# A change to a kernel

A Trainium2 kernel in raw Bass. Each change is traced through the code before it is run; then its result is given, and at the end why.

## The inputs

From the reference program:

~~~python
D_MODEL = 1024
BATCH = 1
SEQ = 1024
DEPTH = 1
DEC_BATCH = 8
DEC_SEQ = 8
PAST_LEN = 8192
PAGE_SIZE = 128
D_MIX = D_MODEL
D_A = D_MIX // 2
D_B = D_MIX - D_A
HEAD_DIM = 128
N_HEADS_A = D_A // HEAD_DIM
CONV_W = 4
CHUNK = 64
POOL_WINDOWS = (2, 4, 8, 16)
N_POOL_GROUPS = len(POOL_WINDOWS)
POOL_GROUP_DIM = D_B // N_POOL_GROUPS
POOL_BUF = max(POOL_WINDOWS) - 1
N_EXPERT_GROUPS = 4
EXPERTS_PER_GROUP = 8
TOP_K_FINE = 2
D_EXPERT = D_MODEL // 4
ALPHA = (2.0 * DEPTH) ** 0.25
BETA_INIT = (8.0 * DEPTH) ** -0.25
LN_EPS = 1e-5
RMS_EPS = 1e-6
L2_EPS = 1e-6
COL_Q = 0
COL_K = D_A
COL_V = 2 * D_A
COL_Z = 3 * D_A
COL_B = 4 * D_A
COL_A = 4 * D_A + N_HEADS_A
COL_P = 4 * D_A + 2 * N_HEADS_A
D_IN_PROJ = COL_P + D_B
kernel_name = "hymba_gdn_pool_hiermoe_deepnorm_step"
_drawn_inputs = setup_inputs
def setup_inputs(seed: int = 0) -> dict:
    key = jax.random.key(seed)
    ks = jax.random.split(key, 24)
    nrm = lambda k, s, sc: jax.random.normal(k, s, jnp.float32) * sc
    G, E = N_EXPERT_GROUPS, EXPERTS_PER_GROUP
    dt = jnp.exp(jax.random.uniform(ks[6], (DEPTH, N_HEADS_A), minval=math.log(1e-3), maxval=math.log(1e-1)))
    return {
        "x_prompt": nrm(ks[0], (BATCH, SEQ, D_MODEL), 1.0),
        "x_sample": nrm(ks[1], (DEC_BATCH, DEC_SEQ, D_MODEL), 1.0),
        "state_delta": nrm(ks[2], (DEPTH, DEC_BATCH, N_HEADS_A, HEAD_DIM, HEAD_DIM), 0.5),
        "state_conv": nrm(ks[3], (DEPTH, DEC_BATCH, CONV_W - 1, 3 * D_A), 1.0),
        "state_pool": nrm(ks[4], (DEPTH, DEC_BATCH, POOL_BUF, D_B), 1.0),
        "w_in": nrm(ks[5], (DEPTH, D_MODEL, D_IN_PROJ), D_MODEL ** -0.5),
        "conv_w": nrm(ks[7], (DEPTH, CONV_W, 3 * D_A), CONV_W ** -0.5),
        "a_log": jnp.log(jax.random.uniform(ks[8], (DEPTH, N_HEADS_A), minval=1.0, maxval=16.0)),
        "dt_bias": dt + jnp.log(-jnp.expm1(-dt)),
        "gdn_norm_w": 1.0 + nrm(ks[9], (DEPTH, HEAD_DIM), 0.02),
        "pool_w": nrm(ks[10], (DEPTH, N_POOL_GROUPS, POOL_GROUP_DIM, POOL_GROUP_DIM), POOL_GROUP_DIM ** -0.5),
        "pool_scale": 1.0 + nrm(ks[11], (DEPTH, D_B), 0.02),
        "w_out": nrm(ks[12], (DEPTH, D_MIX, D_MODEL), BETA_INIT * D_MIX ** -0.5),
        "ln1_g": 1.0 + nrm(ks[13], (DEPTH, D_MODEL), 0.02),
        "ln1_b": nrm(ks[14], (DEPTH, D_MODEL), 0.02),
        "w_rg": nrm(ks[15], (DEPTH, D_MODEL, G), D_MODEL ** -0.5),
        "b_rg": nrm(ks[16], (DEPTH, G), 0.01),
        "w_re": nrm(ks[17], (DEPTH, D_MODEL, G * E), D_MODEL ** -0.5),
        "b_re": nrm(ks[18], (DEPTH, G * E), 0.01),
        "w_gate": nrm(ks[19], (DEPTH, G, E, D_MODEL, D_EXPERT), D_MODEL ** -0.5),
        "w_up": nrm(ks[20], (DEPTH, G, E, D_MODEL, D_EXPERT), D_MODEL ** -0.5),
        "w_down": nrm(ks[21], (DEPTH, G, E, D_EXPERT, D_MODEL), BETA_INIT * D_EXPERT ** -0.5),
        "ln2_g": 1.0 + nrm(ks[22], (DEPTH, D_MODEL), 0.02),
        "ln2_b": nrm(ks[23], (DEPTH, D_MODEL), 0.02),
    }
def setup_inputs(seed=0):
    import zlib
    import numpy as np
    out = dict(_drawn_inputs(seed))
    spreads = {}
    factors = {'gdn_norm_w': 19.269,
     'pool_scale': 22.415,
     'b_rg': 20.809,
     'b_re': 15.648,
     'ln2_g': 22.529,
     'ln2_b': 23.184}
    for name, (base, spread) in spreads.items():
        noise = np.random.default_rng([zlib.crc32(name.encode()), seed]).standard_normal(out[name].shape)
        drawn = base * np.exp(spread * noise) if base else spread * noise
        out[name] = __import__('jax').numpy.asarray(drawn.astype(out[name].dtype))
    for name, factor in factors.items():
        out[name] = (out[name] * factor).astype(out[name].dtype)
    return out
~~~

## The kernel

This version passes the check below. Parts that the changes do not touch are left out, as marked.

~~~python
from contextlib import ExitStack
import numpy as np
import concourse.bass as bass
from concourse import mybir
from concourse.bass import ds
F32 = mybir.dt.float32
I32 = mybir.dt.int32
ALU = mybir.AluOpType
ACT = mybir.ActivationFunctionType
AX = mybir.AxisListType
P = 128
D = 1024
KT = D // P
SEQ = 1024
NSEQ, DSEQ = 8, 8
NS = NSEQ * DSEQ
T = SEQ + NS
PT = SEQ // P
NT = PT + 1
TP = NT * P
# ... lines 21 to 25 left out
PC = 384
NCONV = 3 * DA // P
G = 4
# ... lines 29 to 32 left out
EPG = 8
NE = G * EPG
FE = 256
# ... lines 36 to 44 left out
SLOTS = TP
NLIST = NE + 1
CAP = 96
MAXOV = 24
GROUP = 4
# ... lines 50 to 58 stand in the diff
CFLAT = CRAW - CH
PSEG = PH + DSEQ
PAIRS = NCONV // 2
# ... lines 62 to 68 left out
def constants():
# ... lines 70 to 72 left out
    same = (seq_r == seq_c) & (row < NS) & (col < NS)
    parts = {
# ... lines 75 to 86 left out
    parts["i8"] = (row % DSEQ == np.arange(DSEQ)[None, :]) & (row < NS)
    parts["s8"] = (row % DSEQ < np.arange(DSEQ)[None, :]) & (row < NS)
    parts["seqmask"] = (seq_r == np.arange(NSEQ)[None, :]) & (row < NS)
    rc = np.zeros((G, PH))
    for g in range(G):
        rc[g] = 1.0 / np.minimum(np.arange(PH) + 1, 2 << g)
    parts["rc"] = np.broadcast_to(rc.reshape(1, -1), (P, G * PH))
    parts["w4"] = np.broadcast_to(G - np.arange(G)[None, :], (P, G))
# ... lines 95 to 102 stand in the diff
    parts["rank"] = np.broadcast_to(np.arange(MAXOV)[None, :], (P, MAXOV))
    at, cols = 0, []
    for name, a in parts.items():
        a = np.broadcast_to(a, (P, a.shape[1])).astype(np.float32)
        CONST[name] = (at, a.shape[1])
        at += a.shape[1]
        cols.append(a)
    return np.ascontiguousarray(np.concatenate(cols, axis=1))
def empty_lists():
    lists = np.zeros((NLIST * SLOTS, 4), np.int32)
    lists[:, 0:2] = SKIP
    return lists
def build(nc, cst_d, empty_d, xt_d, wcol_d, small_d, x_d, xs_d, sdelta_d, sconv_d, spool_d, w_in_d, conv_w_d, a_log_d, dt_d, gnw_d, pool_w_d,
          pscale_d, w_out_d, ln1g_d, ln1b_d, wrg_d, brg_d, wre_d, bre_d, wgu_d, wdn_d, ln2g_d, ln2b_d,
          yp_o, ys_o, dp_o, dsm_o, tails_o, old_o, yb_d, h_d, y2_d, tab_d, xc_d, xct_d, a32_d, a8_d, xt8_d, gt_d):
    pe, dve, act, pool, sp = nc.tensor, nc.vector, nc.scalar, nc.gpsimd, nc.sync
    whole = ExitStack()
    def sb(name, shape, dt=F32, ctx=whole):
        return ctx.enter_context(nc.sbuf_tensor(name, shape, dt))
    def pb(name, shape, ctx):
        return ctx.enter_context(nc.psum_tensor(name, shape, F32))
    def phase(stack):
        mine = []
        def sem(name):
            mine.append(nc.alloc_semaphore(name))
            return mine[-1]
        def give_back():
            nc.clear_and_free_semaphores(mine)
# ... lines 131 to 133 left out
    def bc(ap, n):
        return ap.unsqueeze(len(ap.shape)).broadcast_to(tuple(ap.shape) + (n,))
    def mid(ap, n):
        return ap.unsqueeze(1).broadcast_to((ap.shape[0], n) + tuple(ap.shape[1:]))
# ... lines 138 to 144 left out
    with whole:
        nconst = sum(n for _, n in CONST.values())
        cst = sb("cst", [P, nconst])
        def C(name):
            at, n = CONST[name]
            return cst[:, at:at + n]
# ... lines 151 to 160 left out
        half = sb("half", [P, NT * H])
# ... lines 162 to 165 left out
        base = sb("base", [P, NE])
        GU, DN = KT * 2 * FE, FE // P * D
        NA, ND, EARLY = 3, 2, 2
        space = sb("space", [P, 4 * GU + NA * DN])
# ... lines 170 to 173 left out
        kept = phase(whole)
# ... lines 175 to 179 left out
        with ExitStack() as c1:
# ... lines 181 to 289 left out
            with nc.Block() as block:
                @block.sync
                def _(e):
# ... lines 293 to 720 left out
                def _(e):
                    chain = [0]
                    def link(ins):
                        chain[0] += 1
                        ins.then_inc(gch, 1)
                        e.wait_ge(gch, chain[0])
                    def convolve_one(i, par):
# ... lines 728 to 738 left out
                        for j in range(CW):
                            w = ccol[:, c, NSEQ * CH + j:NSEQ * CH + j + 1]
                            out = cv[:, 0:CFLAT]
                            if j == 0:
                                ins = dve.tensor_scalar(out, raw_of(i, par)[:, 0:CFLAT], w, None, ALU.mult)
                            else:
                                ins = dve.scalar_tensor_tensor(out=out, in0=raw_of(i, par)[:, j:CFLAT + j],
# ... lines 746 to 813 left out
                        link(dve.tensor_tensor(sq8, bank, mid(C("same")[0:NS, 0:NS], H), ALU.mult))
# ... lines 815 to 873 left out
                    dve.scalar_tensor_tensor(out=g1[:, :, :], in0=gdec[:, :, :], scalar=2.0, in1=g2[:, :, :],
                                             op0=ALU.mult, op1=ALU.subtract).then_inc(ba_ready, 1)
# ... lines 876 to 910 left out
                    def plink(ins):
                        chain2[0] += 1
                        ins.then_inc(poolc, 1)
                        e.wait_ge(poolc, chain2[0])
                    for g in range(G):
# ... lines 916 to 922 left out
                        src, bufs = ub[par], [psA, psB]
                        for lv in range(g + 1):
# ... lines 925 to 927 left out
                            src = dst
# ... lines 929 to 940 left out
                            eliminate(a8[:, :, :], r8[:, :, :], u8[:, :, :], DSEQ, 0, DSEQ - 1)
                            finish_inverse()
# ... lines 943 to 948 stand in the diff
            return ap.rearrange("p (c d) -> p c d", d=D)
        hres = rows_of[:, 0:NT * D].rearrange("p (t d) -> p t d", d=D)
        wgu_e = [gu_of(rows_of[:, k * GU:(k + 1) * GU]) for k in range(EARLY)]
        wgu_a = [gu_of(rows_of[:, NT * D:NT * D + GU])] + [gu_of(space[:, k * GU:(k + 1) * GU]) for k in (2, 1)]
        wgu_s = [gu_of(space[:, k * GU:(k + 1) * GU]) for k in (0, 3)]
        wdn_a = [dn_of(space[:, 4 * GU + k * DN:4 * GU + (k + 1) * DN]) for k in range(NA)]
        wdn_s = [dn_of(gates_of[:, k * DN:(k + 1) * DN]) for k in range(ND)]
        lst = sb("lst", [P, NPASS + 1, 4], I32, ctx=weights)
# ... lines 957 to 964 stand in the diff
        def load_picked(n, m=P):
# ... lines 966 to 972 stand in the diff
        def gather_rows(q):
            pool.indirect_dma_start(xg[q % 2][:, :], None, h_d, bass.IndirectOffsetOnAxis(ap=lst[:, q, 1:2], axis=0),
                                    bounds_check=TP - 1, oob_is_err=False).then_inc(gathered[q % 2], 16)
        gu_e_in = [kept(f"gu_e_in{k}") for k in range(EARLY)]
        gu_a_in, dn_a_in = ([kept(f"{n}{i}") for i in range(NA)] for n in ("gu_a_in", "dn_a_in"))
        gu_s_in, dn_s_in = ([kept(f"{n}{i}") for i in range(ND)] for n in ("gu_s_in", "dn_s_in"))
        def gu_rows(expert):
            return wgu_d[ds(expert, 1)].rearrange("a p k f -> (a p) k f")
# ... lines 981 to 1003 stand in the diff
                taken[0] += n
                return space[:, taken[0] - n:taken[0]]
            def mat():
                return part(H * P).rearrange("p (h d) -> p h d", d=P)
            wout = part(2 * H * D).rearrange("p (k n) -> p k n", n=D)
            lng, lnb = part(D), part(D)
            part(ROOM - 2 * H * D - 2 * D)
            kd, qk, ybt, vs = ([mat(), mat()] for _ in range(4))
            kq = [part(2 * H * P).rearrange("p (h d) -> p h d", d=P) for _ in range(2)]
            rhs, grow, egr, dT, aT, X, XT, Y, st, vn, on = (mat() for _ in range(11))
# ... lines 1014 to 1096 left out
            with nc.Block() as block:
                @block.sync
                def _(e):
                    def load_yb(n):
                        sp.dma_start(ybt[n % 2], yb_d[:, :, at(n)].rearrange("g p t -> p g t")).then_inc(yb_in[n % 2], 16)
                    sp.dma_start(wblk[1], gate_columns(3)).then_inc(z_in[1], 16)
                    sp.dma_start(grow_of(0).rearrange("p h t -> p (h t)"), decays(0)).then_inc(grow_in, 16)
                    sp.dma_start(grow_of(1).rearrange("p h t -> p (h t)"), decays(1)).then_inc(grow1_in, 16)
                    sp.dma_start(xt8[:, :, :].rearrange("p h i -> p (h i)"), xt8_d).then_inc(x8_in, 16)
                    for hh in range(H):
                        sp.dma_start(st_s[hh], sdelta_d[0, :, hh].rearrange("s d e -> d s e")).then_inc(sst_in, 16)
                    sp.dma_start(xct.rearrange("p n i -> p (n i)"), xct_d).then_inc(xc_in, 16)
                    sp.dma_start(xc.rearrange("p n i -> p (n i)"), xc_d).then_inc(xc_in, 16)
# ... lines 1110 to 1112 left out
                    sp.dma_start(wout, w_out_d[0].rearrange("(k p) n -> p k n", p=P)).then_inc(wo_in, 16)
# ... lines 1114 to 1116 left out
                    def step(p, i, a, r):
# ... lines 1118 to 1131 left out
                        if a == SAMPLE:
                            e.wait_ge(ds_done, H)
                            sp.dma_start(xt[0:NS, :], xs_d.rearrange("s t d -> (s t) d")).then_inc(xt_in, 16)
# ... lines 1135 to 1138 left out
                        if a == LAST:
                            e.wait_ge(st_ready, NT)
                            sp.dma_start(dp_o[0, 0].rearrange("h d e -> d h e"), st).then_inc(delta_out, 16)
# ... lines 1142 to 1150 left out
                        elif r is not None:
                            e.wait_ge(norm_ready, r + 1)
                            sp.dma_start(xt[:, :], x_d[0, at(r + 1), :]).then_inc(xt_in, 16)
                            e.wait_ge(h_ready, r + 1)
                            sp.dma_start(h_d[at(r), :], h[:, :]).then_inc(h_out, 16)
# ... lines 1156 to 1160 left out
                def _(e):
                    def scatter(r):
                        for k in range(2):
                            e.wait_ge(slot_ready, r + 1)
                            pool.indirect_dma_start(tab_d, bass.IndirectOffsetOnAxis(
                                ap=sloti[:, k, ORDER[r]:ORDER[r] + 1], axis=0), entry[:, k, ORDER[r], :], None,
                                bounds_check=NLIST * SLOTS - 1, oob_is_err=False).then_inc(listed, 16)
                    def step(p, i, a, r):
# ... lines 1169 to 1173 left out
                        if p == 2:
                            e.wait_ge(z_done, 2)
                            e.dma_start(lng[:, :], ln1g_d.broadcast_to((P, D))).then_inc(ln_in, 16)
                            e.dma_start(lnb[:, :], ln1b_d.broadcast_to((P, D))).then_inc(ln_in, 16)
# ... lines 1178 to 1216 left out
                def _(e):
# ... lines 1218 to 1221 left out
                    def mix(a, *ks):
                        for k in ks:
                            src, kk = (ybt[a % 2], k - H) if k >= H else (yaT, k)
# ... lines 1225 to 1470 left out
                def _(e):
                    chain = [0]
                    def link(ins):
                        chain[0] += 1
                        ins.then_inc(rt, 1)
                        e.wait_ge(rt, chain[0])
# ... lines 1477 to 1582 left out
                    dve.tensor_copy(base[:, :], C("slot0"))
# ... lines 1584 to 1587 left out
                    def step(p, i, a, r):
# ... lines 1589 to 1596 left out
                        if a is not None:
                            e.wait_ge(ks_done, a + 1)
                            dve.tensor_tensor(rhs[0:m], vs[a % 2][0:m], heads(b[3])[0:m], ALU.subtract).then_inc(rhs_ready, 1)
# ... lines 1600 to 1607 left out
                        if whole_tile:
                            e.wait_ge(xc_in, 32)
                            dve.tensor_tensor(spread(X), expand(xc, i), block_mask(), ALU.mult).then_inc(x_ready, 1)
# ... lines 1611 to 1652 left out
                        if whole_tile:
# ... lines 1654 to 1656 left out
                            dve.tensor_tensor(X[:, :, :], X[:, :, :], heads(b[1]), ALU.subtract).then_inc(x64_ready, 1)
# ... lines 1658 to 1700 left out
                        if r is not None:
# ... lines 1702 to 1711 left out
                            dve.tensor_tensor(logits[:, :], b[1][:, 0:G + NE], brt[:, :], ALU.add).then_inc(lg_ready, 1)
# ... lines 1713 to 1719 left out
        with ExitStack() as c4:
            pr = range(2)
            def two(name, shape, dt=F32):
                return [sb(f"{name}{k}", shape, dt, ctx=c4) for k in pr]
            olst = sb("olst", [P, 4], I32, ctx=c4)
            xgT = two("xgT", [P, KT, P])
            sg, ac, acT = two("sg", [P, FE]), two("ac", [P, FE]), two("acT", [P, FE // P, P])
            yo = two("yo", [P, D])
            spare = sb("spare4", [P, 2], ctx=c4)
# ... lines 1729 to 1734 stand in the diff
            carried, hres_in = S("carried"), S("hres_in")
            wgu_o = gu_of(rows_of[:, 0:GU])
            wdn_o = dn_of(rows_of[:, GU:GU + DN])
            xg_o, yo_o, xgT_o = (rows_of[:, GU + DN + k * D:GU + DN + (k + 1) * D] for k in range(3))
# ... lines 1739 to 1745 stand in the diff
            ac_ready, ac_turned, acT_ready, dn_done = (S(n) for n in ("ac_ready", "ac_turned", "acT_ready",
                                                                      "dn_done"))
            yo_ready, ochain = S("yo_ready"), S("ochain")
            ov_in, ov_listed, ov_gathered, ov_free = (S(n) for n in ("ov_in", "ov_listed", "ov_gathered", "ov_free"))
            ov_turned, ov_xT_ready, ov_gu_done, ov_silu = (S(n) for n in ("ov_turned", "ov_xT_ready", "ov_gu_done",
                                                                          "ov_silu"))
            ov_ac_ready, ov_ac_turned, ov_acT_ready, ov_dn_done, ov_yo_ready, ov_cleared = (S(n) for n in (
# ... lines 1753 to 1758 stand in the diff
                if q >= 2:
                    semaphore, n = landed(q - 2)
                    e.wait_ge(semaphore, n)
            def overflow(e, body):
                e.wait_ge(order_ready, 1)
                more = e.value_load(novl[0:1, 0:1], min_val=0, max_val=MAXOV)
                with e.Fori(0, more) as q:
                    body(q)
            with nc.Block() as block:
                @block.sync
                def _(e):
                    def body(q):
                        expert = e.value_load(order[0:1, ds(q, 1), 0], min_val=0, max_val=NE - 1)
                        row = e.value_load(order[0:1, ds(q, 1), 1], min_val=0, max_val=NE * SLOTS)
                        e.wait_ge(ov_free, 16 * q + 16)
                        sp.dma_start(olst[:, :], tab_d[ds(row, P), :]).then_inc(ov_listed, 16)
                        e.wait_ge(gu_done, EARLY)
                        e.wait_ge(ov_dn_done, q + 1)
                        sp.dma_start(wgu_o, gu_rows(expert)).then_inc(ov_in, 16)
                        sp.dma_start(wdn_o, dn_rows(expert)).then_inc(ov_in, 16)
                    e.wait_ge(gathered[1], 16)
# ... lines 1780 to 1799 stand in the diff
                    for q in range(last - 1, last + 1):
                        semaphore, n = landed(q)
                        e.wait_ge(semaphore, n)
                    for n in range(NB):
                        load_picked(n)
                    e.wait_ge(hres_in, 16 * NT)
# ... lines 1806 to 1813 stand in the diff
                        e.wait_ge(yo_ready, 2 * q + 2)
                        pool.indirect_dma_start(y2_d, bass.IndirectOffsetOnAxis(ap=lst[:, q, 0:1], axis=0),
                                                yo[q % 2][:, :], None, bounds_check=2 * TP - 1, oob_is_err=False
# ... lines 1817 to 1831 left out
                    e.wait_ge(lst_in[0], 32)
                    for q in range(2):
                        gather_rows(q)
                    pool.dma_start(olst[:, :], tab_d[NE * SLOTS:NE * SLOTS + P, :]).then_inc(ov_free, 16)
                    gather(2)
                    for q in range(NPASS):
                        if q == EARLY:
                            e.wait_ge(gu_done, EARLY)
# ... lines 1840 to 1854 left out
                def _(e):
# ... lines 1856 to 1863 left out
                    def turn_ac(i, k):
                        e.wait_ge(ac_ready, i + 1)
                        for c in range(FE // P):
# ... lines 1867 to 1889 stand in the diff
                        wait(e, yo_ready, 2 * q)
# ... lines 1891 to 1897 stand in the diff
                        e.wait_ge(xgT_ready, 2 * QO + 4)
                        e.wait_ge(ov_gathered, 16 * q + 16)
                        for c in range(KT):
                            bank, at = b[c // H], (c % H) * P
                            done = pe.transpose(bank[:, at:at + P], xg_o[:, c * P:(c + 1) * P], C("ident"))
                        done.then_inc(ov_turned, 1)
                        e.wait_ge(ov_xT_ready, 2 * q + 2)
                        e.wait_ge(ov_in, 32 * q + 32)
                        for c in range(KT):
                            done = pe.matmul(b[2][:, :], xgT_o[:, c, :], wgu_o[:, c, :], start=(c == 0),
                                             stop=(c == KT - 1))
                        done.then_inc(ov_gu_done, 1)
                        e.wait_ge(ov_ac_ready, q + 1)
                        for c in range(FE // P):
                            done = pe.transpose(b[4][:, c * P:(c + 1) * P], ac_o[:, c * P:(c + 1) * P], C("ident"))
                        done.then_inc(ov_ac_turned, 1)
                        e.wait_ge(ov_acT_ready, q + 1)
                        e.wait_ge(yo_ready, 2 * QO - 2)
                        for half in range(2):
                            for c in range(FE // P):
                                done = pe.matmul(b[6 + half][:, :], acT_o[:, c, :],
                                                 wdn_o[:, c, half * 512:(half + 1) * 512],
                                                 start=(c == 0), stop=(c == FE // P - 1))
                        done.then_inc(ov_dn_done, 1)
# ... lines 1922 to 1939 left out
                def silu(e, i, k):
                    e.wait_ge(gu_done, i + 1)
                    act.activation(sg[k][:, :], b[2 + k][:, 0:FE], ACT.Silu).then_inc(silu_ready, 1)
                def ac_turned_s(e, i, k):
                    e.wait_ge(ac_turned, i + 1)
                    act.activation(acT[k][:, :, :].rearrange("p c t -> p (c t)"), b[4 + k][:, 0:FE], ACT.Copy
                                   ).then_inc(acT_ready, 1)
                def out_s(e, i, k):
                    e.wait_ge(dn_done, i + 1)
                    act.activation(yo[k][:, 0:512], b[6][:, :], ACT.Copy).then_inc(yo_ready, 1)
# ... lines 1950 to 1957 stand in the diff
                                       ).then_inc(ov_xT_ready, 1)
                        e.wait_ge(ov_gu_done, q + 1)
                        act.activation(sg_o, b[2][:, 0:FE], ACT.Silu).then_inc(ov_silu, 1)
# ... lines 1961 to 1967 left out
                    for q in range(NPASS):
                        if q + 1 < NPASS:
# ... lines 1970 to 1972 left out
                        silu(e, q, q % 2)
                        if q >= 1:
# ... lines 1975 to 1990 stand in the diff
                                                      op0=ALU.is_gt, op1=ALU.add))
                    src, dst = cuma, cumb
                    link(dve.tensor_copy(src[:, :], nov[:, :]))
                    for sh in (1, 2, 4, 8, 16):
                        dve.tensor_copy(dst[:, 0:sh], src[:, 0:sh])
                        link(dve.tensor_tensor(dst[:, sh:], src[:, sh:], src[:, 0:NE - sh], ALU.add))
# ... lines 1997 to 2016 stand in the diff
                                    ).then_inc(xgT_ready, 1)
                def gate(e, i, k, entry):
                    e.wait_ge(silu_ready, i + 1)
                    dve.scalar_tensor_tensor(out=ac[k][:, :], in0=sg[k][:, :], scalar=entry.bitcast(F32),
                                             in1=b[2 + k][:, FE:], op0=ALU.mult, op1=ALU.mult).then_inc(ac_ready, 1)
                def out_v(e, i, k):
                    e.wait_ge(dn_done, i + 1)
                    dve.tensor_copy(yo[k][:, 512:], b[7][:, :]).then_inc(yo_ready, 1)
                @block.vector
                def _(e):
# ... lines 2027 to 2037 left out
                    for q in range(NPASS):
                        if q + 1 < NPASS:
# ... lines 2040 to 2049 stand in the diff
                            out_v(e, q - 1, (q - 1) % 2)
                    yo_free(e, last)
                    out_v(e, last, last % 2)
        with ExitStack() as c5:
# ... lines 2054 to 2056 left out
            res = each("res", [P, D])
# ... lines 2058 to 2064 left out
            chn, first = S("chn2"), S("first")
# ... lines 2066 to 2068 left out
            with nc.Block() as block:
                @block.sync
                def _(e):
# ... lines 2072 to 2079 left out
                def done(i, k):
# ... lines 2081 to 2087 left out
                def _(e):
                    e.wait_ge(ln_in, 32)
                    def step(i, k):
# ... lines 2091 to 2094 left out
                    def add_bias(i, k):
                        e.wait_ge(norm_ready[k], i + 1)
                        pool.tensor_tensor(done(i, k), done(i, k), lnb[:, :], ALU.add).then_inc(out_ready[k], 1)
# ... lines 2098 to 2106 left out
                def _(e):
                    def step(i, k):
# ... lines 2109 to 2120 left out
                def _(e):
                    def step(i, k):
                        e.wait_ge(g_ready[k], i + 1)
                        e.wait_ge(rstd_ready[k], i + 1)
                        act.activation(done(i, k), done(i, k), ACT.Copy, scale=rstd[k][:, :]).then_inc(norm_ready[k], 1)
                    def store(i, k):
                        e.wait_ge(out_ready[k], i + 1)
                        act.dma_start(yp_o[0, ds((NB * i + k) * P, P), :], done(i, k)).then_inc(stored[k], 16)
# ... lines 2129 to 2139 left out
                def _(e):
                    def front(i, k):
                        at = (NB * i + k) * 2
                        ln = [0]
                        def link(ins):
                            ln[0] += 1
                            ins.then_inc(chn, 1)
                            e.wait_ge(chn, at + ln[0])
                        total = ysum[k][:, :]
                        if isinstance(i, int) and i == k == 0:
                            e.wait_ge(in_ready[0], 16)
                            total = picked[0][:, 0:D]
                            dve.tensor_tensor(total, total, picked[0][:, D:], ALU.add).then_inc(first, 1)
                            e.wait_ge(first, 1)
# ... lines 2154 to 2167 left out
                    def scale(i, k):
                        if k == 0 and isinstance(i, int):
                            e.wait_ge(ln_in, 32)
                        dve.scalar_tensor_tensor(out=done(i, k), in0=res[k][:, :], scalar=mv[k][:, 0:1], in1=lng[:, :],
                                                 op0=ALU.subtract, op1=ALU.mult).then_inc(g_ready[k], 1)
# ... lines 2173 to 2185 left out
def laid_out(inputs):
# ... lines 2187 to 2194 left out
    parts = {
# ... lines 2196 to 2214 left out
def kernel(**inputs):
# ... lines 2216 to 2224 left out
    args = [nc.dram_tensor(name, a.shape, mybir.dt.from_np(a.dtype), kind="ExternalInput").ap()
            for name, a in arrays.items()]
    for i, shape in enumerate(OUTPUTS):
        args.append(nc.dram_tensor(f"out_{i}_dram", shape, F32, kind="ExternalOutput").ap())
    args.append(nc.dram_tensor("pooled_dram", (G, P, TP), F32, kind="Internal").ap())
    args.append(nc.dram_tensor("h_dram", (TP, D), F32, kind="Internal").ap())
    args.append(nc.dram_tensor("picked_dram", (2 * TP, D), F32, kind="Internal").ap())
    args.append(nc.dram_tensor("lists_dram", (NLIST * SLOTS, 4), I32, kind="Internal").ap())
    args.append(nc.dram_tensor("blocks_dram", (P, NB32 * SUB), F32, kind="Internal").ap())
    args.append(nc.dram_tensor("turned_dram", (P, NB32 * SUB), F32, kind="Internal").ap())
    args.append(nc.dram_tensor("coupling_dram", (P, NB32 * SUB), F32, kind="Internal").ap())
    args.append(nc.dram_tensor("small_dram", (NS, H * DSEQ), F32, kind="Internal").ap())
    args.append(nc.dram_tensor("small_turned_dram", (NS, H * DSEQ), F32, kind="Internal").ap())
    args.append(nc.dram_tensor("decay_dram", (NT, H * P), F32, kind="Internal").ap())
# ... lines 2239 to 2243 left out
~~~

## The check

Each version is built for the chip and then run in the instruction-level simulator with its race detector on. The run must end, and the outputs must be finite and agree with the reference within bounds. A version can fail by a data race, a semaphore race, a deadlock, NaN or inf, wrong values, a read of memory that it has not written, or a refusal by the build. The simulator fills memory that was never written with NaN and refuses most reads of bytes that still belong to an earlier tile.

## Change 1, to the kernel above

~~~diff
--- before.py
+++ after.py
@@ -50,9 +50,17 @@
 CG = P // GROUP
 SUB = 32
 NB32 = PT * H
-NPASS = NE // GROUP * (GROUP - 1) - 1
-LOOPED = NE - 2
-CAPS = [CAP] * LOOPED + [0, 2 * (P // GROUP)]
+FIXED = range(4, 12)
+RANKED = NE - len(FIXED)
+OWN3, OWN2 = GROUP - 1, GROUP // 2
+GROUPS = [((0, 1, 2), OWN3, 3), ((4, 5, 6), OWN3, 7),
+          ((1, 2, 3), OWN3, 4), ((12,), OWN2, 13), ((14,), OWN2, 15), ((5, 6, 7), OWN3, 8), ((16,), OWN2, 17),
+          ((18,), OWN2, 19), ((20,), OWN2, 21), ((9,), OWN3, 23), ((10, 11), OWN3, 22)]
+NFIXED = 2
+PASSES = [(g, j) for g, (own_of, _, _) in enumerate(GROUPS) for j in range(len(own_of))]
+NPASS = len(PASSES)
+FIRST = [PASSES.index((g, 0)) for g in range(len(GROUPS))]
+LISTS_AT = {1: (2,), 2: (3, 4), 3: (5,), 4: (6, 7), 5: (8, 9), 6: (10,)}
 SKIP = 1 << 20
 CSEG = CH + DSEQ
 CRAW = CH + SEQ + NSEQ * CSEG
@@ -95,8 +103,9 @@
     parts["w8"] = np.broadcast_to(EPG - np.arange(EPG)[None, :], (P, EPG))
     parts["slot0"] = np.broadcast_to(SLOTS * np.arange(NE)[None, :], (P, NE))
     tok = np.arange(NT)[None, :] * P + row
-    parts["slotcap"] = np.broadcast_to((SLOTS * np.arange(NE) + np.array(CAPS))[None, :], (P, NE))
-    parts["capstep"] = np.broadcast_to(np.append(np.diff(CAPS), 0)[None, :], (P, NE))
+    expert = np.arange(NE)
+    parts["expert"] = np.broadcast_to(expert[None, :], (P, NE))
+    parts["keybias"] = np.broadcast_to((-expert - 1e6 * np.isin(expert, list(FIXED)))[None, :], (P, NE))
     parts["token"] = tok
     parts["valid"] = tok < T
     parts["skip"] = np.where(tok < T, 0.0, float(SKIP))
@@ -943,6 +952,7 @@
         weights = whole.enter_context(ExitStack())
         order = sb("order", [1, MAXOV, 2], I32, ctx=weights)
         novl = sb("novl", [1, 1], I32, ctx=weights)
+        by_rank = sb("by_rank", [1, RANKED, 2], I32, ctx=weights)
         def gu_of(ap):
             return ap.rearrange("p (k f) -> p k f", f=2 * FE)
         def dn_of(ap):
@@ -957,8 +967,8 @@
         xg = [sb(f"xg{k}", [P, D], ctx=weights) for k in range(2)]
         NB = 3
         picked = [space[:, GU + k * 2 * D:GU + (k + 1) * 2 * D] for k in range(NB)]
-        ln2g, ln2b = (space[:, k * D:(k + 1) * D] for k in range(2))
-        listed, order_ready = kept("listed"), kept("order_ready")
+        ln2g, ln2b = (space[:, 3 * GU + k * D:3 * GU + (k + 1) * D] for k in range(2))
+        listed, order_ready, rank_ready = kept("listed"), kept("order_ready"), kept("rank_ready")
         gathered = [kept(f"gathered{k}") for k in range(2)]
         in_ready, ln2_in = [kept(f"in_ready{k}") for k in range(NB)], kept("ln2_in")
         y2_v = y2_d.rearrange("(t k) d -> t (k d)", k=2)
@@ -966,7 +976,7 @@
             sp.dma_start(picked[n % NB][0:m, :], y2_v[n * P:n * P + m, :]).then_inc(in_ready[n % NB], 16)
         def load_list(g, semaphore):
             seg, at = P - CG, slice((GROUP - 1) * g, (GROUP - 1) * (g + 1))
-            mine = tab_d[GROUP * g * SLOTS:shared(g) * SLOTS, :].rearrange("(j s) c -> s j c", s=SLOTS)
+            mine = tab_d[own((GROUP - 1) * g) * SLOTS:shared(g) * SLOTS, :].rearrange("(j s) c -> s j c", s=SLOTS)
             theirs = tab_d[shared(g) * SLOTS:shared(g) * SLOTS + CAP, :].rearrange("(j s) c -> s j c", s=CG)
             act.dma_start(lst[0:seg, at, :], mine[0:seg, :, :]).then_inc(semaphore, 16)
             act.dma_start(lst[seg:, at, :], theirs).then_inc(semaphore, 16)
@@ -981,23 +991,28 @@
         def dn_rows(expert):
             return wdn_d[ds(expert, 1)].rearrange("a p c d -> (a p) c d")
         def own(q):
-            return GROUP * (q // (GROUP - 1)) + q % (GROUP - 1)
+            g, j = PASSES[q]
+            return FIXED[GROUPS[g][0][j]]
         def shared(g):
-            return GROUP * g + GROUP - 1
+            return FIXED[GROUPS[g][2]]
         def gu_slot(q):
             return wgu_e[q] if q < EARLY else wgu_a[(q - EARLY) % NA]
         def gu_in(q):
             return gu_e_in[q] if q < EARLY else gu_a_in[(q - EARLY) % NA]
         def gu_count(q):
             return 16 if q < EARLY else 16 * ((q - EARLY) // NA) + 16
-        def load_own_gu(q):
-            sp.dma_start(gu_slot(q), gu_rows(own(q))).then_inc(gu_in(q), 16)
-        def load_own_dn(q):
-            sp.dma_start(wdn_a[q % NA], dn_rows(own(q))).then_inc(dn_a_in[q % NA], 16)
-        def load_shared_gu(g):
-            sp.dma_start(wgu_s[g % ND], gu_rows(shared(g))).then_inc(gu_s_in[g % ND], 16)
-        def load_shared_dn(g):
-            sp.dma_start(wdn_s[g % ND], dn_rows(shared(g))).then_inc(dn_s_in[g % ND], 16)
+        def load_own_gu(q, expert=None):
+            expert = own(q) if expert is None else expert
+            sp.dma_start(gu_slot(q), gu_rows(expert)).then_inc(gu_in(q), 16)
+        def load_own_dn(q, expert=None):
+            expert = own(q) if expert is None else expert
+            sp.dma_start(wdn_a[q % NA], dn_rows(expert)).then_inc(dn_a_in[q % NA], 16)
+        def load_shared_gu(g, expert=None):
+            expert = shared(g) if expert is None else expert
+            sp.dma_start(wgu_s[g % ND], gu_rows(expert)).then_inc(gu_s_in[g % ND], 16)
+        def load_shared_dn(g, expert=None):
+            expert = shared(g) if expert is None else expert
+            sp.dma_start(wdn_s[g % ND], dn_rows(expert)).then_inc(dn_s_in[g % ND], 16)
         with ExitStack() as c2:
             taken = [0]
             def part(n):
@@ -1729,6 +1744,8 @@
             nov, cuma, cumb = (sb(n, [P, NE], ctx=c4) for n in ("nov", "cuma", "cumb"))
             ove, ovs = (sb(n, [P, MAXOV], ctx=c4) for n in ("ove", "ovs"))
             cmpm = sb("cmpm", [P, MAXOV, NE], ctx=c4)
+            above = sb("above", [P, NE, NE], ctx=c4)
+            key, rank, caps, step, told = (sb(n, [P, NE], ctx=c4) for n in ("key", "rank", "caps", "capstep", "told"))
             b = [pb(f"e{i}", [P, 512], c4) for i in range(8)]
             S = phase(c4)
             S2 = lambda n: [S(f"{n}{i}") for i in pr]
@@ -1739,7 +1756,7 @@
             xgT_o = xgT_o.rearrange("p (c t) -> p c t", t=P)
             sg_o, ac_o = (rows_of[:, NT * D + GU + k * FE:NT * D + GU + (k + 1) * FE] for k in range(2))
             acT_o = gates_of[:, ND * DN:ND * DN + FE].rearrange("p (c t) -> p c t", t=P)
-            lst_in = [S(f"lst_in{g}") for g in range(NE // GROUP)]
+            lst_in = [S(f"lst_in{g}") for g in range(len(GROUPS))]
             scattered = S2("scattered")
             xg_turned, xgT_ready, gu_done, silu_ready = (S(n) for n in ("xg_turned", "xgT_ready", "gu_done",
                                                                         "silu_ready"))
@@ -1753,6 +1770,8 @@
                 "ov_ac_ready", "ov_ac_turned", "ov_acT_ready", "ov_dn_done", "ov_yo_ready", "ov_cleared"))
             last = NPASS - 1
             QO = 4
+            def lists(g):
+                return 32 if g < NFIXED else 16 * len(GROUPS[g][0]) + 16
             def landed(q):
                 return scattered[q % 2], 16 * (q // 2) + 16
             def yo_free(e, q):
@@ -1780,20 +1799,30 @@
                     load_own_gu(3)
                     load_own_gu(4)
                     overflow(e, body)
+                    def expert_of(g, r):
+                        if g < NFIXED:
+                            return FIXED[r]
+                        return e.value_load(by_rank[0:1, r:r + 1, 0], min_val=0, max_val=NE - 1)
+                    e.wait_ge(rank_ready, 1)
                     for q in range(NA, NPASS):
+                        g, j = PASSES[q]
+                        mine = expert_of(g, GROUPS[g][0][j])
                         if q >= EARLY + NA:
                             e.wait_ge(gu_done, q - NA + 1)
-                            load_own_gu(q)
+                            load_own_gu(q, mine)
                         e.wait_ge(dn_done, q - NA + 1)
-                        load_own_dn(q)
-                        g = (q + 1) // (GROUP - 1)
-                        if q % (GROUP - 1) == GROUP - 2 and g < NE // GROUP:
-                            load_shared_gu(g)
-                            load_shared_dn(g)
+                        load_own_dn(q, mine)
+                        if j == 0 and g >= NFIXED:
+                            theirs = expert_of(g, GROUPS[g][2])
+                            e.wait_ge(gu_done, FIRST[g - 1])
+                            load_shared_gu(g, theirs)
+                            e.wait_ge(dn_done, FIRST[g - 1])
+                            load_shared_dn(g, theirs)
                     more = e.value_load(novl[0:1, 0:1], min_val=0, max_val=MAXOV)
                     e.wait_ge(ov_free, more * 16 + 16)
                     for t in range(NT):
                         sp.dma_start(hres[:, t, :], h_d[t * P:(t + 1) * P, :]).then_inc(hres_in, 16)
+                    e.wait_ge(gu_done, FIRST[-1])
                     sp.dma_start(ln2g, ln2g_d.broadcast_to((P, D))).then_inc(ln2_in, 16)
                     sp.dma_start(ln2b, ln2b_d.broadcast_to((P, D))).then_inc(ln2_in, 16)
                     e.wait_ge(gu_done, NPASS)
@@ -1806,8 +1835,9 @@
                 @block.gpsimd
                 def _(e):
                     def gather(q):
-                        if q % (GROUP - 1) == 0:
-                            e.wait_ge(lst_in[q // (GROUP - 1)], 32)
+                        g, j = PASSES[q]
+                        if j == 0:
+                            e.wait_ge(lst_in[g], lists(g))
                         e.wait_ge(xg_turned, q - 1)
                         gather_rows(q)
                     def scatter(q):
@@ -1867,23 +1897,23 @@
                             last = pe.transpose(b[4 + k][:, c * P:(c + 1) * P], ac[k][:, c * P:(c + 1) * P],
                                                 C("ident"))
                         last.then_inc(ac_turned, 1)
-                    def four(out, lhsT, mine, theirs, start, stop):
+                    def four(strips, out, lhsT, mine, theirs, start, stop):
                         for j in range(GROUP):
                             at = slice(j * CG, (j + 1) * CG)
-                            last = pe.matmul(out[at, :], lhsT[:, at], theirs if j == GROUP - 1 else mine,
+                            last = pe.matmul(out[at, :], lhsT[:, at], mine if j < strips else theirs,
                                              start=start, stop=stop)
                         return last
                     def gate_up(q):
-                        k, g = q % 2, q // (GROUP - 1)
+                        k, g = q % 2, PASSES[q][0]
                         e.wait_ge(xgT_ready, 2 * q + 2)
                         e.wait_ge(gu_in(q), gu_count(q))
                         e.wait_ge(gu_s_in[g % ND], 16 * (g // ND) + 16)
                         for c in range(KT):
-                            done = four(b[2 + k], xgT[k][:, c, :], gu_slot(q)[:, c, :], wgu_s[g % ND][:, c, :],
+                            done = four(GROUPS[g][1], b[2 + k], xgT[k][:, c, :], gu_slot(q)[:, c, :], wgu_s[g % ND][:, c, :],
                                         c == 0, c == KT - 1)
                         done.then_inc(gu_done, 1)
                     def down(q):
-                        k, g = q % 2, q // (GROUP - 1)
+                        k, g = q % 2, PASSES[q][0]
                         e.wait_ge(acT_ready, q + 1)
                         e.wait_ge(dn_a_in[q % NA], 16 * (q // NA) + 16)
                         e.wait_ge(dn_s_in[g % ND], 16 * (g // ND) + 16)
@@ -1891,7 +1921,7 @@
                         for half in range(2):
                             n = slice(half * 512, (half + 1) * 512)
                             for c in range(FE // P):
-                                done = four(b[6 + half], acT[k][:, c, :], wdn_a[q % NA][:, c, n],
+                                done = four(GROUPS[g][1], b[6 + half], acT[k][:, c, :], wdn_a[q % NA][:, c, n],
                                             wdn_s[g % ND][:, c, n], c == 0, c == FE // P - 1)
                         done.then_inc(dn_done, 1)
                     def body(q):
@@ -1950,8 +1980,18 @@
                 @block.scalar
                 def _(e):
                     e.wait_ge(listed, 16 * 2 * NT)
-                    for g in range(NE // GROUP):
+                    for g in range(NFIXED):
                         load_list(g, lst_in[g])
+                    def row_of(r):
+                        return e.value_load(by_rank[0:1, r:r + 1, 1], min_val=0, max_val=NE * SLOTS)
+                    def ranked_list(g):
+                        mine, strips, theirs = GROUPS[g]
+                        seg, n = strips * CG, len(mine)
+                        for j, r in enumerate(mine):
+                            act.dma_start(lst[0:seg, FIRST[g] + j, :], tab_d[ds(row_of(r), seg), :]
+                                          ).then_inc(lst_in[g], 16)
+                        rest = tab_d[ds(row_of(theirs), n * (P - seg)), :].rearrange("(j s) c -> s j c", s=P - seg)
+                        act.dma_start(lst[seg:, FIRST[g]:FIRST[g] + n, :], rest).then_inc(lst_in[g], 16)
                     def body(q):
                         e.wait_ge(ov_turned, q + 1)
                         act.activation(xgT_o[:, 0:H, :].rearrange("p c t -> p (c t)"), b[0][:, :], ACT.Copy
@@ -1975,16 +2015,43 @@
                             yo_free(e, q - 1)
                             out_s(e, q - 1, (q - 1) % 2)
                         ac_turned_s(e, q, q % 2)
+                        if q in LISTS_AT:
+                            e.wait_ge(rank_ready, 1)
+                            for g in LISTS_AT[q]:
+                                ranked_list(g)
                     yo_free(e, last)
                     out_s(e, last, last % 2)
+                chained = [0]
+                def ranks(e):
+                    def link(ins):
+                        chained[0] += 1
+                        ins.then_inc(ochain, 1)
+                        e.wait_ge(ochain, chained[0])
+                    link(dve.tensor_tensor(key[:, :], base[:, :], C("slot0"), ALU.subtract))
+                    link(dve.scalar_tensor_tensor(out=key[:, :], in0=key[:, :], scalar=float(NE), in1=C("keybias"),
+                                                  op0=ALU.mult, op1=ALU.add))
+                    link(dve.tensor_tensor(above[:, :, :], mid(key[:, :], NE), bc(key[:, :], NE), ALU.is_gt))
+                    link(dve.tensor_reduce(rank[:, :], above[:, :, :], AX.X, ALU.add))
+                    link(dve.tensor_tensor(cmpm[:, :, :], mid(rank[:, :], RANKED), bc(C("rank"), NE), ALU.is_equal))
+                    link(dve.tensor_tensor(cmpm[:, :, :], cmpm[:, :, :], mid(C("expert"), RANKED), ALU.mult))
+                    link(dve.tensor_reduce(ove[:, :], cmpm[:, :, :], AX.X, ALU.add))
+                    dve.tensor_copy(by_rank[0:1, :, 0], ove[0:1, :])
+                    link(dve.tensor_scalar(ovs[:, :], ove[:, :], float(SLOTS), None, ALU.mult))
+                    dve.tensor_copy(by_rank[0:1, :, 1], ovs[0:1, :]).then_inc(rank_ready, 1)
                 def overflow_order(e):
-                    chain = [0]
                     def link(ins):
-                        chain[0] += 1
+                        chained[0] += 1
                         ins.then_inc(ochain, 1)
-                        e.wait_ge(ochain, chain[0])
+                        e.wait_ge(ochain, chained[0])
+                    link(dve.tensor_scalar(caps[:, :], rank[:, :], 1.0, float(CAP), ALU.is_ge, ALU.mult))
+                    for first, more in ((12, -CG), (23, -CG), (24, 2 * CG)):
+                        link(dve.tensor_scalar(told[:, :], rank[:, :], float(first), float(more), ALU.is_ge, ALU.mult))
+                        link(dve.tensor_tensor(caps[:, :], caps[:, :], told[:, :], ALU.add))
+                    link(dve.memset(step[:, :], 0.0))
+                    link(dve.tensor_tensor(step[:, 0:NE - 1], caps[:, 1:], caps[:, 0:NE - 1], ALU.subtract))
                     cnt = cumb[:, :]
-                    link(dve.tensor_tensor(cnt, base[:, :], C("slotcap"), ALU.subtract))
+                    link(dve.tensor_tensor(cnt, base[:, :], C("slot0"), ALU.subtract))
+                    link(dve.tensor_tensor(cnt, cnt, caps[:, :], ALU.subtract))
                     link(dve.memset(nov[:, :], 0.0))
                     for j in range(NT):
                         link(dve.scalar_tensor_tensor(out=nov[:, :], in0=cnt, scalar=float(j * P), in1=nov[:, :],
@@ -1997,20 +2064,21 @@
                         src, dst = dst, src
                     link(dve.tensor_tensor(cmpm[:, :, :], mid(src[:, :], MAXOV), bc(C("rank"), NE), ALU.is_le))
                     link(dve.tensor_reduce(ove[:, :], cmpm[:, :, :], AX.X, ALU.add))
-                    link(dve.scalar_tensor_tensor(out=nov[:, :], in0=nov[:, :], scalar=float(P), in1=C("capstep"),
+                    link(dve.scalar_tensor_tensor(out=nov[:, :], in0=nov[:, :], scalar=float(P), in1=step[:, :],
                                                   op0=ALU.mult, op1=ALU.subtract))
                     link(dve.tensor_tensor(cmpm[:, :, :], cmpm[:, :, :], mid(nov[:, :], MAXOV), ALU.mult))
                     link(dve.tensor_reduce(ovs[:, :], cmpm[:, :, :], AX.X, ALU.add))
                     link(dve.scalar_tensor_tensor(out=ovs[:, :], in0=C("rank"), scalar=float(P), in1=ovs[:, :],
                                                   op0=ALU.mult, op1=ALU.subtract))
-                    link(dve.tensor_scalar(ovs[:, :], ovs[:, :], float(CAP), None, ALU.add))
+                    link(dve.tensor_scalar(ovs[:, :], ovs[:, :], caps[:, 0:1], None, ALU.add))
                     link(dve.scalar_tensor_tensor(out=ovs[:, :], in0=ove[:, :], scalar=float(SLOTS), in1=ovs[:, :],
                                                   op0=ALU.mult, op1=ALU.add))
                     link(dve.tensor_scalar(ovs[:, :], ovs[:, :], float(NE * SLOTS), None, ALU.min))
                     link(dve.tensor_scalar(ove[:, :], ove[:, :], float(NE - 1), None, ALU.min))
                     dve.tensor_copy(order[0:1, :, 0], ove[0:1, :])
                     dve.tensor_copy(order[0:1, :, 1], ovs[0:1, :])
-                    dve.tensor_copy(novl[0:1, :], src[0:1, NE - 1:NE]).then_inc(order_ready, 1)
+                    link(dve.tensor_scalar(told[:, 0:1], src[:, NE - 1:NE], 1.0, None, ALU.max))
+                    dve.tensor_copy(novl[0:1, :], told[0:1, 0:1]).then_inc(order_ready, 1)
                 def x_turned_v(e, i, k):
                     e.wait_ge(xg_turned, i + 1)
                     dve.tensor_copy(xgT[k][:, H:, :].rearrange("p c t -> p (c t)"), b[1][:, :]
@@ -2040,10 +2108,12 @@
                             x_turned_v(e, q + 1, (q + 1) % 2)
                         if q == QO:
                             overflow(e, body)
-                        if q % (GROUP - 1) == 0:
-                            e.wait_ge(lst_in[q // (GROUP - 1)], 32)
+                        if PASSES[q][1] == 0:
+                            e.wait_ge(lst_in[PASSES[q][0]], lists(PASSES[q][0]))
                         gate(e, q, q % 2, lst[:, q, 2:3])
                         if q == 0:
+                            ranks(e)
+                        if q == 1:
                             overflow_order(e)
                         if q >= 1:
                             yo_free(e, q - 1)
~~~

### Trace

1. The hunks in order.
 - Constants: `GROUPS`, `PASSES`, `NPASS`, `FIRST`, `LISTS_AT`; `slotcap` and `capstep` give way to `expert` and `keybias`.
 - `by_rank` [1, 24, 2] I32; ln2g/ln2b move to `3 * GU`; new `rank_ready`.
 - `load_list` takes its start from `own(...)`; the loaders take an expert.
 - New SBUF `above` [P, 32, 32] and five [P, 32] tiles.
 - Sync loop: run-time experts, shared loads gated by `gu_done` and `dn_done`.
 - Gpsimd gather uses `lists(g)`; PE `four` takes `strips`.
 - Scalar: `ranked_list` after pass q.
 - Vector: `ranks` after gate 0, `overflow_order` after gate 1, at least one overflow trip.

2. Geometry. FIXED holds 4..11, so RANKED = 24. Group sizes are 3,3,3,1,1,3,1,1,1,1,2 = 18 passes. FIRST = 0,3,6,9,10,11,14,15,16,17,18 would need the sum: 3+3+3+1+1+3+1+1+1+1+2 = 20. So NPASS = 20 and FIRST = 0,3,6,9,10,11,14,15,16,17,18. `lst` has 21 entries. Own 20 plus shared 11 = 31 roles. Indices used: 0,1,2,3 (group 0), 4..7 (group 1), then `GROUPS` group 2 uses 1,2,3,4.

3. Are indices 0..7 in groups 0 and 1 positions in FIXED, and later ones ranks? `expert_of` returns `FIXED[r]` only for g < 2, otherwise `by_rank`. Ranks in groups 2..10: 1,2,3,4; 12,13; 14,15; 5,6,7,8; 16,17; 18,19; 20,21; 9,23; 10,11,22. That covers 1..23 once each; rank 0 is missing. With 8 fixed, 31 experts have capacity and rank 0 has none.

4. Is rank 0 the least loaded? `above[p,i,j] = key[j] > key[i]` if `mid` varies the last axis and `bc` the middle one. `mid(key, NE)` is [P, NE, NE] with element key[j]; `bc` gives key[i]. rank[i] counts larger keys, so rank 0 is the most loaded. `keybias` of -1e6 puts fixed experts at ranks 24..31. Caps: rank≥1 gives 96; ≥12 gives 64; ≥23 gives 32; ≥24 gives 96. Rank 0 has cap 0 and is served wholly by overflow, which has at least one trip by `max(…, 1)`.

5. Do caps match passes? Fixed groups: own 96, shared 32*3 = 96. Group 2: own 1,2,3 at 96, shared 4 gets 3*32 = 96. Groups 3,4,6,7,8 have two strips: own 64, shared 64; ranks 12..21 match 64. Group 5: 96 each. Group 9: rank 9 with 3 strips 96, rank 23 with 32. Group 10: 10 and 11 at 96, rank 22 gets 2*32 = 64. All match.

6. Static `load_list` for g = 0: `own(0)` = FIXED[0] = 4, `shared(0)` = FIXED[3] = 7; rows 4*SLOTS to 7*SLOTS, three experts. For g = 1, `own(3)` = 8, shared 11. Slices 0:3 and 3:6 agree with FIRST.

7. Where do by_rank values come from? `base` after routing is slot0 plus count; key = count*32 − e, less 1e6 for the fixed experts. Fixed keys near −1e6 remain exact in fp32 below 2^24, and ties are broken by −e. Is base final in phase 4? It was already read by the old `overflow_order`. rank 24 entries of `cmpm` use `C("rank")`, which has MAXOV = 24 columns = RANKED, so the [P,24,32] shapes agree. The `expert` values times equality are summed. `by_rank` partition 0 gets expert and expert*SLOTS, with SLOTS = 1152; 31*1152 = 35712 is exact.

8. Is the first `tensor_copy` into `by_rank` covered by `rank_ready`? It carries no increment, but the following `link` op on the same in-order engine has one and is waited on before the second copy, which increments `rank_ready`. VectorE is strict FIFO, so the earlier write is complete. `ove` is next rewritten in `overflow_order`, by the same engine after many links. The last copy reads `ovs`, later rewritten after several waited links.

9. `rank_ready` consumers are sync and scalar, each waiting for 1. Scalar first uses it at q = 1, after `ac_turned_s`. The vector runs `ranks` after gate 0 without foreign waits. Gate 1 follows on the vector, so no cycle there. `kept` semaphores may be cleared at the end; only one increment occurs.

10. List arrival against gather. The gpsimd gathers q+2 or so: `gather(2)` first, and later `gather(q + …)` in left-out lines. `gather(6)` needs lst_in[2] = 64, issued by scalar after pass q = 1. `gather(9)`, `(10)` need groups 3, 4 issued at q = 2; `(11)` at q = 3; `(14)`, `(15)` at q = 4; `(16)`,`(17)` at 5; `(18)` at 6. The scalar overflow loop position, around QO, is partly left out; lists for group 2 precede pass 4. No list is late. `lists(g)`: 16*len+16; `ranked_list` issues len own DMAs and one rest: equal. Group 9: 32, two DMAs.

11. Can the `rest` read go past an intended range? Group 3: n = 1, P−seg = 64, 64 rows. Group 10: 2*32 rows, viewed "(j s) c -> s j c". Destination `lst[96:, 18:20, :]` matches. Group 2: 96 rows. Start partitions 64 and 96 hold for a DMA. The overflow row for rank 0 is expert*SLOTS + 128*k. `value_load` max NE*SLOTS = 36864, with `tab_d` at 33*1152 = 38016 rows: fits plus 128.

12. Weight slots. Own gu: q≥2 uses `wgu_a[(q-2)%3]`, reused after gu_done ≥ q−2, i.e. pass q−3 done. Loop q from 3 to 19: loads gu for q ≥ 5, with 2..4 loaded earlier. dn for q≥3 waits dn_done q−2. Shared g≥2 is loaded at j == 0, waits gu_done ≥ FIRST[g−1], so all of group g−2 is finished. For g = 2: at q = 6 waits gu_done ≥ 3; fine. Groups 0 and 1 must be preloaded; the old loop loaded shared weights at q = 2 mod 3, q ≥ 5 → g = 2, so g = 0 and 1 were preloaded earlier in old code too. Counts: 16*(g//2)+16 agree.

13. Deadlock in sync? At q = 6 sync waits gu_done ≥ 4, dn_done ≥ 4, then shared waits 3. At q = 11, gu_done ≥ 9, FIRST[4] = 10: needs pass 9 done, whose weights were loaded. dn_done ≥ 10 likewise. At q = 15 (g = 7) FIRST[6] = 14; q = 18: FIRST[9] = 17, gates 0..16. Group 8's shared at q = 16 waits FIRST[7] = 15. All passes below q are loaded. dn of pass 16 needs `yo_free`, satisfied by scatters. No cycle.

14. ln2g at 3*GU: `space` slots are `wgu_s` = 0, 3 and `wgu_a` = 2, 1. Slot 3 is wgu_s[1], used by odd groups; last odd group is 9, pass 17. gu_done ≥ FIRST[-1] = 18 covers it. Group 10 is even: wgu_s[0] at slot 0. Does ln2 at 3*GU to 3*GU+2048 overlap `picked`? GU = 8*512 = 4096; picked spans GU + 3*2048 = 4096..10240; 3*GU = 12288. Disjoint. Picked covers slots 1, 2 only, loaded after gu_done = NPASS. Phase 5 names ln2g/ln2b under the same handles. Its `each("res")` are fresh tiles.

15. Overflow weights lie in `rows_of[:, 0:GU + DN]`, waits gu_done ≥ EARLY: unchanged. `overflow_order` is now after gate 1, while sync waits `order_ready` in overflow before the q loop. Do passes 0, 1 need anything beyond? gu 2, 3, 4 are already issued before; gate 1 needs pass 1 only. PE overflow occurs at about QO; QO=4 passes need dn 3: it is loaded after overflow at `range(NA, …)`. PE overflow waits yo_ready ≥ 2*QO−2 = 6, passes 0..2. dn 3 is needed by down(3), after it in order presumably as before. Does scalar's overflow body precede a list that gather needs? Group 2 list is already out at q = 1.

16. The sync body: `e.wait_ge(ov_dn_done, q+1)` for trip q: this needs an initial increment, present before. With the forced trip, rank 0's expert always has positive count for drawn inputs; if none, row is clamped to NE*SLOTS with skip entries. nov for rank 0 with cap 0: ceil(count/128). ovs start formula: P*r − Σ(nov[e]*P − step[e]) + caps[0]. For e* = the expert, sum over e<e* of steps = caps[e*] − caps[0]; thus start is caps[e*] + P*(r − cum). Correct. Is MAXOV = 24 enough? The sum is small.

17. Is `cnt` (cumb) free in `overflow_order`, and `caps[:, 0:1]` a legal pointer scalar? It is fp32, same quadrant, settled by many waits. `told[:, 0:1]` is linked before `novl`. The `first, more` loop reuses `told` after links. The two-op scalar forms (is_ge, mult) are legal VectorE forms. `order` copies precede the linked op. `chained` is shared, so ochain targets continue 1.. correctly, one engine.

18. Space: `above` adds 4096 B, five tiles 640 B, `by_rank` 192 B, `lst` loses or gains: old NPASS = 23, so 24 entries become 21. The old constants shrink equally (2*32 replaced by 2*32). About 4.9 KB growth; the totals cannot be formed since the sizes of other tensors are left out.

19. PSUM strips in `four`: outputs at partitions 0, 32, 64, 96, each quadrant with its own start; with strips = 2 the mine/theirs choice matches the list's split at 64. `gate` takes `lst[:, q, 2:3]`; vector waits lists at j == 0 for the whole group, and the x gather in gpsimd waits likewise.

20. Register pressure: sync makes two `value_load`s per role for up to 25 roles, scalar 25. Whether the builder frees those registers is not shown; raw values are per-engine. The Trainium skill does not say how many exist. The scalar value_load of `by_rank` occurs inside straight code after `rank_ready`.

21. Forecast: the riskiest new accesses are the shared-slot reuse, closed by `e.wait_ge(gu_done, FIRST[g - 1])`, and ln2g over slot 3, closed by `e.wait_ge(gu_done, FIRST[-1])`. Residual doubts are SBUF space and register supply. A pass is expected.

Verdict before the run: it passes the check (chance of passing: 77 in 100).

### Result

The version passed the check.

## Why change 1 passed

A near version failed with a data race:

~~~text
RaceCondition: Single-core race (core 0)
WRITE(space) without proper synchronization with prior op WRITE(space) that updates gu_s_in0 to 96, but this WRITE only waited on gu_s_in0 >= 80 since its last clear or decrement (5 increments before that are not counted). Both are SDMA packets (numbered per (queue, engine) ring, over the whole run, in the order their producers registered them): prior is packets on HWDGE queue of SP (qSPDynamicHW) engines 0,1,2,3,4,5,6,7,8,9,10,11,12,13,14,15 (#134 on engine 0); current is packets on HWDGE queue of SP (qSPDynamicHW) engines 0,1,2,3,4,5,6,7,8,9,10,11,12,13,14,15 (#147 on engine 0): same ring (e [cut]
[cut]
~~~

From that version to this one:

~~~diff
--- before.py
+++ after.py
@@ -968,5 +968,5 @@
         NB = 3
         picked = [space[:, GU + k * 2 * D:GU + (k + 1) * 2 * D] for k in range(NB)]
-        ln2g, ln2b = (space[:, k * D:(k + 1) * D] for k in range(2))
+        ln2g, ln2b = (space[:, 3 * GU + k * D:3 * GU + (k + 1) * D] for k in range(2))
         listed, order_ready, rank_ready = kept("listed"), kept("order_ready"), kept("rank_ready")
         gathered = [kept(f"gathered{k}") for k in range(2)]
@@ -1823,4 +1823,5 @@
                     for t in range(NT):
                         sp.dma_start(hres[:, t, :], h_d[t * P:(t + 1) * P, :]).then_inc(hres_in, 16)
+                    e.wait_ge(gu_done, FIRST[-1])
                     sp.dma_start(ln2g, ln2g_d.broadcast_to((P, D))).then_inc(ln2_in, 16)
                     sp.dma_start(ln2b, ln2b_d.broadcast_to((P, D))).then_inc(ln2_in, 16)
~~~

The weakest place is the load of `ln2g` and `ln2b` into `space` while late shared weights are still in use. Slot 0 is `wgu_s[0]`, used by even groups. Group 10 reloads it at q = 18, the sixth increment of `gu_s_in0`, to 96. The sync loop ends at q = 19 with only `gu_done` and `dn_done` at least 17. Those cover passes 0 to 16, so at most group 8's load, value 80.

The near version put `ln2g` at slot 0. Its message names exactly 96 against 80; the second write is the `ln2g` or `ln2b` load, the only writes into slot 0 that the printed lines issue after group 10's. The same ring gives no order: by the Trainium skill's DMA page a later DMA may finish its write first, and only the completion semaphore orders them.

Now both go to `3 * GU`, which is `wgu_s[1]`, last used by group 9 in pass 17. `e.wait_ge(gu_done, FIRST[-1])` waits for 18, so pass 17 has read its weights, and its matmuls had waited for `gu_s_in[1]` at 80. Slot 3 without that wait: not run.

In the kernel before the change slot 0 last held group 6. The last `gu_done` wait, 20, meant passes 18 and 19 had seen that load; pass 20's read was likely covered by left-out TensorE order.

On a chip. No chip run of this version is shown, and a pass in the simulator leaves that open.

The trace in hindsight. The forecast was right. Step 14 decided it: slot 3, group 9, pass 17, `FIRST[-1]` = 18.

Step 2 writes "= 18 passes"; the sizes sum to 20, as that step then corrects. Step 20 is false in "two `value_load`s per role for up to 25 roles, scalar 25": `expert_of` makes one, and groups 2 to 10 hold 14 own plus 9 shared, 23 roles on each engine.

Left-out lines carry step 10 (gather points), step 12 (preloads), step 15 (pass 3's order) and step 16 (initial `ov_dn_done`). "The sum is small" in step 16 is a guess. The pass settles the doubts on SBUF space and register supply.

To carry over. When a change alters which pass last uses a weight slot, recheck every later tensor laid over that slot: find the last DMA into it and its last reader, and the wait before the new DMA that covers both.
